# A change to a kernel

A Trainium2 kernel in Tile. Each change is traced through the code before it is run; then its result is given, and at the end why.

## The inputs

From the reference program:

~~~python
D_MODEL = 2048
BATCH = 1
SEQ = 512
DEPTH = 1
HEAD_DIM = 64
MIX_WIDTH = D_MODEL
SWA_WIDTH = 3 * MIX_WIDTH // 8
SWA_HEADS = SWA_WIDTH // HEAD_DIM
SWA_KV_HEADS = SWA_HEADS // 3
SWA_GROUP = SWA_HEADS // SWA_KV_HEADS
WINDOW = 128
SWA_BLOCK = 128
REL_BUCKETS = 32
REL_MAX_DIST = 128
GLA_WIDTH = 3 * MIX_WIDTH // 8
GLA_HEADS = 4
GLA_DV = GLA_WIDTH // GLA_HEADS
GLA_DK = GLA_DV // 2
GLA_LOWRANK = 16
GLA_CHUNK = 64
GATE_NORMALIZER = 16.0
GATE_LOG_MIN = -1.0
SB_WIDTH = MIX_WIDTH - SWA_WIDTH - GLA_WIDTH
SB_HEADS = SB_WIDTH // HEAD_DIM
SB_BLOCK = 128
D_FF = 4 * D_MODEL
RMS_EPS = 1e-6
NEG_INF = -1e30
PROJ_SIZES = (
    SWA_WIDTH, SWA_KV_HEADS * HEAD_DIM, SWA_KV_HEADS * HEAD_DIM,
    GLA_HEADS * GLA_DK, GLA_HEADS * GLA_DK, GLA_WIDTH, GLA_WIDTH, GLA_LOWRANK,
    SB_WIDTH, SB_WIDTH, SB_WIDTH,
)
PROJ_WIDTH = sum(PROJ_SIZES)
kernel_name = 'hybrid_swa_gla_stickbreak_block'
_drawn_inputs = setup_inputs
def setup_inputs(seed: int = 0) -> dict:
    key = jax.random.key(seed)
    ks = jax.random.split(key, 15)
    f32 = jnp.float32
    def nrm(k, shape, scale):
        return jax.random.normal(k, shape, f32) * scale
    def gain(k, shape):
        return 1.0 + 0.05 * jax.random.normal(k, shape, f32)
    return {
        'x': nrm(ks[0], (BATCH, SEQ, D_MODEL), 1.0),
        'norm_mix': gain(ks[1], (DEPTH, D_MODEL)),
        'w_in': nrm(ks[2], (DEPTH, D_MODEL, PROJ_WIDTH), D_MODEL ** -0.5),
        'swa_sinks': nrm(ks[3], (DEPTH, SWA_HEADS), 0.5),
        'rel_bias': nrm(ks[4], (REL_BUCKETS, SWA_HEADS), 0.5),
        'gla_gate_w': nrm(ks[5], (DEPTH, GLA_LOWRANK, GLA_HEADS * GLA_DK), GLA_LOWRANK ** -0.5),
        'gla_gate_b': nrm(ks[6], (DEPTH, GLA_HEADS * GLA_DK), 0.1),
        'gla_norm': gain(ks[7], (DEPTH, GLA_DV)),
        'swa_out_norm': gain(ks[8], (DEPTH, SWA_WIDTH)),
        'sb_out_norm': gain(ks[9], (DEPTH, SB_WIDTH)),
        'w_out': nrm(ks[10], (DEPTH, MIX_WIDTH, D_MODEL), MIX_WIDTH ** -0.5),
        'norm_mlp': gain(ks[11], (DEPTH, D_MODEL)),
        'w_mlp_in': nrm(ks[12], (DEPTH, D_MODEL, D_FF), D_MODEL ** -0.5),
        'w_mlp_out': nrm(ks[13], (DEPTH, D_FF, D_MODEL), D_FF ** -0.5),
        'norm_final': gain(ks[14], (D_MODEL,)),
    }
def setup_inputs(seed=0):
    import zlib
    import numpy as np
    out = dict(_drawn_inputs(seed))
    spreads = {}
    factors = {'swa_sinks': 5.782,
     'gla_gate_b': 4.081,
     'gla_norm': 10.212,
     'sb_out_norm': 7.697,
     'swa_out_norm': 4.263,
     'norm_mlp': 2.99}
    for name, (base, spread) in spreads.items():
        noise = np.random.default_rng([zlib.crc32(name.encode()), seed]).standard_normal(out[name].shape)
        drawn = base * np.exp(spread * noise) if base else spread * noise
        out[name] = __import__('jax').numpy.asarray(drawn.astype(out[name].dtype))
    for name, factor in factors.items():
        out[name] = (out[name] * factor).astype(out[name].dtype)
    return out
~~~

## The kernel

This version passes the check below.

~~~python
import math
from contextlib import ExitStack, nullcontext
import numpy as np
import concourse.bass as bass
import concourse.tile as tile
from concourse import mybir
from concourse._compat import with_exitstack
F32 = mybir.dt.float32
F32R = mybir.dt.float32r
BF16 = mybir.dt.bfloat16
I32 = mybir.dt.int32
AF = mybir.ActivationFunctionType
ALU = mybir.AluOpType
AX = mybir.AxisListType
P = 128
SEQ = 512
NT = SEQ // P
DM = 2048
DFF = 8192
HD = 64
SWA_H = 12
SWA_KV = 4
GLA_H = 4
DK = 96
DV = 192
LR = 16
SB_H = 8
EPS = 1e-6
NEG = -1e30
O_AQ, O_AK, O_AV = 0, 768, 1024
O_BQ, O_BK, O_BV, O_BR, O_LR = 1280, 1664, 2048, 2816, 3584
O_CQ, O_CK, O_CV = 3600, 4112, 4624
def host_constants():
    f = np.float32
    c = np.zeros((P, 4 * P + 2), f)
    i = np.arange(P)
    same = (i[:, None] // 64) == (i[None, :] // 64)
    c[:, 0:P] = np.eye(P, dtype=f)
    c[:, P : 2 * P] = ((i[:, None] <= i[None, :]) & same).astype(f)
    c[:, 2 * P : 3 * P] = ((i[:, None] > i[None, :]) & same).astype(f)
    c[:, 3 * P] = i < 64
    c[:, 3 * P + 1] = i >= 64
    c[:, 3 * P + 2 :] = np.where(i[None, :] >= i[:, None], f(NEG), f(0))
    dist = 255 - np.arange(384)
    inside = (dist >= 0) & (dist < 128)
    d = np.clip(dist, 0, 127)
    ratio = np.log(np.maximum(d, 1).astype(f) / f(16)) / f(math.log(128 / 16))
    large = np.minimum(16 + (ratio * f(16)).astype(np.int32), 31)
    bucket = np.where(d < 16, d, large)
    oh = np.zeros((33, 384), f)
    oh[bucket[inside], np.nonzero(inside)[0]] = 1
    oh[32] = np.where(inside, f(0), f(NEG))
    return c, oh
@with_exitstack
def trunk(ctx, tc, x, norm_mix, w_in, sinks, rel_bias, gate_w, gate_b, gla_norm,
          swa_norm, sb_norm, w_out, norm_mlp, w1, w2, norm_final, hconst, honehot, out):
    nc = tc.nc
    V, S, G, T = nc.vector, nc.scalar, nc.gpsimd, nc.tensor
    S.preload_act_table_set("natural_log_exp_and_others")
    cst = ctx.enter_context(tc.tile_pool(name="cst", bufs=1))
    wp = ctx.enter_context(tc.tile_pool(name="wp", bufs=2))
    tp4 = ctx.enter_context(tc.tile_pool(name="tp4", bufs=4))
    sm = ctx.enter_context(tc.tile_pool(name="sm", bufs=4))
    dp = ctx.enter_context(tc.tile_pool(name="dp", bufs=1, space=bass.MemoryType.DRAM))
    pg = ctx.enter_context(tc.tile_pool(name="pg", bufs=4, space=bass.MemoryType.PSUM))
    pz = ctx.enter_context(tc.tile_pool(name="pz", bufs=4, space=bass.MemoryType.PSUM))
    def bcast(src, n, parts=P):
        return src.rearrange("(o n) -> o n", o=1).broadcast_to([parts, n])
    ident = cst.tile([P, P], F32, name="ident")
    nc.sync.dma_start(ident, hconst[:, 0:P])
    mhalf = cst.tile([P, 4], F32, name="mhalf")
    V.memset(mhalf, -0.5)
    def rsqrt_mean(ss, n, width):
        v = sm.tile([P, n], F32, tag=f"v{n}", name="v")
        V.tensor_scalar(out=v, in0=ss, scalar1=1.0 / width, scalar2=EPS, op0=ALU.mult, op1=ALU.add)
        r = sm.tile([P, n], F32, tag=f"r{n}", name="r")
        G.tensor_tensor(out=r, in0=v, in1=mhalf[:, :n], op=ALU.pow)
        return r
    def split_psum(ps_ap, hi_ap, lo_ap):
        S.activation(hi_ap, ps_ap, AF.Copy)
        V.tensor_tensor(out=lo_ap, in0=ps_ap, in1=hi_ap.bitcast(F32), op=ALU.subtract)
    def weights(segs, first=True):
        parts = []
        with tc.high_priority() if first else nullcontext():
            raw = wp.tile([P, 4, 512], F32, tag="raw", name="raw", bufs=2)
            c = 0
            for ap in segs:
                w = ap.shape[1]
                nc.sync.dma_start(raw[:, :, c : c + w], ap.rearrange("(k p) n -> p k n", p=P))
                c += w
            for half in range(2):
                part = raw[:, 2 * half : 2 * half + 2]
                hi = wp.tile([P, 2, 512], F32R, tag="whi", name="whi", bufs=3)
                lo = wp.tile([P, 2, 512], F32R, tag="wlo", name="wlo", bufs=3)
                S.activation(hi, part, AF.Copy)
                V.tensor_tensor(out=lo, in0=part, in1=hi.bitcast(F32), op=ALU.subtract)
                parts.append((hi, lo))
        return parts
    def products(ps, stat, mov, first, last):
        (sh, sl), (mh, ml) = stat, mov
        T.matmul(ps, lhsT=sh, rhs=mh, start=first, stop=False)
        T.matmul(ps, lhsT=sh, rhs=ml, start=False, stop=False)
        T.matmul(ps, lhsT=sl, rhs=mh, start=False, stop=last)
    def gemm_block(groups, acts, orient, evac, ahead=None):
        banks = []
        ng = len(groups)
        for gi, segs in enumerate(groups):
            wt = ahead(gi) if ahead else weights(segs)
            ah, al = acts[gi]
            for j in range(4):
                if gi == 0:
                    banks.append(pg.tile([P, 512], F32, tag="acc", name="acc"))
                js = slice(j * P, (j + 1) * P)
                for k in range(4):
                    wh, wl = wt[k // 2]
                    kk = k % 2
                    first = gi == 0 and k == 0
                    last = gi == ng - 1 and k == 3
                    if orient == "A":
                        products(banks[j], (ah[:, k, js], al[:, k, js]), (wh[:, kk], wl[:, kk]), first, last)
                    else:
                        products(banks[j], (wh[:, kk, js], wl[:, kk, js]), (ah[:, k], al[:, k]), first, last)
                if gi == ng - 1:
                    evac(j, banks[j])
    ph1 = ExitStack()
    hp = ph1.enter_context(tc.tile_pool(name="hp", bufs=4, side="right"))
    p0 = ph1.enter_context(tc.tile_pool(name="p0", bufs=1))
    ps = ph1.enter_context(tc.tile_pool(name="ps", bufs=1))
    p1 = ph1.enter_context(tc.tile_pool(name="p1", bufs=1))
    def new_h(name):
        return (hp.tile([P, 4, 512], F32R, tag="hh", name=name + "h"),
                hp.tile([P, 4, 512], F32R, tag="hl", name=name + "l"))
    def t4k(name, shape):
        return tp4.tile(list(shape), F32, tag="t", name=name)
    def sa(name, shape=(P, 512), dt=F32):
        return ps.tile(list(shape), dt, tag="sa", name=name, bufs=6)
    def sb(name, shape=(P, 384), dt=F32):
        return p0.tile(list(shape), dt, tag="sb", name=name, bufs=6)
    def own(tag, bufs, name, shape=(P, 512), dt=F32):
        pool = ps if tag in ("raw2", "qkh", "v", "bias") else p0 if tag in ("bqk", "bv", "ob") else p1
        return pool.tile(list(shape), dt, tag=tag, name=name, bufs=bufs)
    def raw2(name):
        return own("raw2", 3, name)
    def qkh(name, shape=(P, 512), dt=F32):
        return own("qkh", 6, name, shape, dt)
    def stage(name):
        return own("stage", 3, name)
    def values(name):
        return own("v", 2, name, (P, NT, HD))
    def junk():
        return tp4.tile([P, 512], BF16, tag="junk", name="junk", bufs=2)
    def kgroups(cols):
        return [[w_in[g * 512 : (g + 1) * 512, a:b] for a, b in cols] for g in range(4)]
    gT = cst.tile([P, 16], F32, name="gT")
    nc.sync.dma_start(gT, norm_mix)
    hT = [new_h(f"hT{q}") for q in range(4)]
    ssq = sm.tile([P, NT, 4], F32, tag="ssq", name="ssq")
    cv_groups = kgroups([(O_CV, O_CV + 512)])
    cv_weights = {}
    for q in range(4):
        xs = []
        for t in range(NT):
            xt = [raw2] * 3 + [qkh] * 6 + [stage] * 3 + [sa] * 4
            xt = xt[4 * q + t]("xt")
            nc.sync.dma_start(xt, x[t * P : (t + 1) * P, q * 512 : (q + 1) * 512])
            xs.append(xt)
        if q < 2:
            cv_weights[q] = weights(cv_groups[q], False)
        for a in range(4):
            tp = pz.tile([P, 512], F32, tag="z", name="tp")
            for t in range(NT):
                T.transpose(out=tp[:, t * P : (t + 1) * P], in_=xs[t][:, a * P : (a + 1) * P], identity=ident)
            g = gT[:, 4 * q + a : 4 * q + a + 1]
            S.activation(hT[q][0][:, a], tp, AF.Copy, scale=g)
            V.scalar_tensor_tensor(out=hT[q][1][:, a], in0=tp, scalar=g, in1=hT[q][0][:, a].bitcast(F32),
                                   op0=ALU.mult, op1=ALU.subtract)
        for t in range(NT):
            S.activation(junk(), xs[t], AF.Square, accum_out=ssq[:, t, q : q + 1])
    ss4 = sm.tile([P, NT], F32, tag="ss4", name="ss4")
    V.reduce_sum(ss4, ssq, axis=AX.X)
    rt = cst.tile([P, NT], F32, name="rt")
    V.tensor_copy(rt, rsqrt_mean(ss4, NT, DM))
    R = p1.tile([P, SEQ], F32, name="R")
    ones = p1.tile([P, P], F32, name="ones")
    V.memset(ones, 1.0)
    def spread_rows():
        rp_ = pz.tile([P, 512], F32, tag="z", name="rps")
        for t in range(NT):
            diag = sb("diag", (P, P))
            V.tensor_scalar_mul(diag, ident, rt[:, t : t + 1])
            T.matmul(rp_[:, t * P : (t + 1) * P], lhsT=ones, rhs=diag, start=True, stop=True)
        V.tensor_copy(R, rp_)
    dmix = {k: dp.tile([SEQ, w], F32, name=f"dmix{k}") for k, w in ((1536, 512), (0, 512), (512, 256), (768, 256), (1024, 512))}
    ev = [0]
    def scale_out(dst, src, scale):
        ev[0] += 1
        if ev[0] % 2:
            S.activation(dst, src, AF.Copy, scale=scale)
        else:
            V.tensor_scalar_mul(dst, src, scale)
    def copy_out(dst, src):
        ev[0] += 1
        if ev[0] % 2:
            S.copy(dst, src)
        else:
            V.tensor_copy(dst, src)
    def ev_rows(dst):
        def f(j, ps):
            tl = stage("rows")
            scale_out(tl, ps, rt[:, j : j + 1])
            nc.sync.dma_start(dst(j), tl)
        return f
    def ev_cols(dst):
        def f(j, ps):
            tl = stage("cols")
            V.tensor_tensor(out=tl, in0=ps, in1=R, op=ALU.mult)
            nc.sync.dma_start(dst[j], tl)
        return f
    def pipeline(items, stages, between=None):
        state = [dict() for _ in items]
        for step in range(len(items) + len(stages) - 1):
            if between and step in between:
                between[step]()
            for si in range(len(stages) - 1, -1, -1):
                k = step - si
                if 0 <= k < len(items):
                    stages[si](state[k], *items[k])
    QS = HD ** -0.5
    dcv = dp.tile([SEQ, 512], F32, name="dcv")
    dcq, dck = ([dp.tile([P, SEQ], F32, name=f"{n}{j}") for j in range(4)] for n in ("dcq", "dck"))
    def cv_ahead(gi):
        return cv_weights[gi] if gi in cv_weights else weights(cv_groups[gi])
    gemm_block(cv_groups, hT, "A", ev_rows(lambda j: dcv[j * P : (j + 1) * P]), cv_ahead)
    spread_rows()
    con = p1.tile([P, 2 * P + 2], F32, name="con")
    nc.sync.dma_start(con, hconst[:, P : 3 * P + 2])
    tri = con[:, 0:P]
    later = con[:, P : 2 * P]
    ind = con[:, 2 * P : 2 * P + 2]
    negf = sb("negf", (P, P))
    nc.sync.dma_start(negf, hconst[:, 3 * P + 2 :])
    identb = p0.tile([P, P], BF16, name="identb")
    negb = p0.tile([P, P], BF16, name="negb")
    V.tensor_copy(identb, ident)
    V.tensor_copy(negb, negf)
    sinkb = ps.tile([P, SWA_H], F32, name="sinkb")
    nc.sync.dma_start(sinkb, bcast(sinks, SWA_H))
    ggla = p1.tile([P, DV], F32, name="ggla")
    nc.sync.dma_start(ggla, bcast(gla_norm, DV))
    gw2 = p1.tile([33, 384], F32, name="gw2")
    nc.sync.dma_start(gw2[0:16], gate_w)
    nc.sync.dma_start(gw2[16:32], gate_w)
    nc.sync.dma_start(gw2[32:33], gate_b.rearrange("(o n) -> o n", o=1))
    rb = p1.tile([33, SWA_H], F32, name="rb")
    nc.sync.dma_start(rb[0:32], rel_bias)
    V.memset(rb[32:33], 1.0)
    oh = sa("oh", (33, 384))
    nc.sync.dma_start(oh, honehot)
    bps = pz.tile([P, 512], F32, tag="z", name="bps")
    T.matmul(bps[:SWA_H, :384], lhsT=rb, rhs=oh, start=True, stop=True)
    bv_sb = sa("bv_sb", (SWA_H, 384))
    V.tensor_copy(bv_sb, bps[:SWA_H, :384])
    bdram = dp.tile([SWA_H, P, 384], F32, name="bdram")
    nc.sync.dma_start(bdram, bv_sb.rearrange("h (o c) -> h o c", o=1).broadcast_to([SWA_H, P, 384]))
    gemm_block(kgroups([(O_CQ, O_CQ + 512)]), hT, "W", ev_cols(dcq))
    gemm_block(kgroups([(O_CK, O_CK + 512)]), hT, "W", ev_cols(dck))
    def twice(src):
        raw = raw2("raw2")
        for u in range(2):
            nc.sync.dma_start(raw[u * HD : (u + 1) * HD], src)
        return raw
    def split_q(raw):
        qh = qkh("qh", dt=F32R)
        S.activation(qh, raw, AF.Copy, scale=QS)
        hi = slice(HD, P)
        V.scalar_tensor_tensor(out=qh[hi], in0=raw[hi], scalar=QS, in1=qh[hi].bitcast(F32),
                               op0=ALU.mult, op1=ALU.subtract)
        return qh
    def split_k(raw):
        kh = qkh("kh", dt=F32R)
        kl = qkh("kl", (HD, 512), F32R)
        S.activation(kh, raw, AF.Copy)
        V.tensor_tensor(out=kl, in0=raw[:HD], in1=kh[:HD].bitcast(F32), op=ALU.subtract)
        return kh, kl
    def qk(z, qh, qs, k, ks, last=True):
        kh, kl = k
        T.matmul(z, lhsT=qh[:, qs], rhs=kh[:, ks], start=True, stop=False, skip_group_check=True)
        T.matmul(z, lhsT=qh[:HD, qs], rhs=kl[:, ks], start=False, stop=last, skip_group_check=True)
    hd, oC = {}, {}
    oc = [t4k("oc", (P, 2, 512)) for _ in range(2)]
    def sb_load(st, h, i):
        if i == 0:
            rows = slice(h % 2 * HD, h % 2 * HD + HD)
            v = values("cv")
            hd[h] = [twice(dcq[h // 2][rows]), twice(dck[h // 2][rows]), v]
            nc.sync.dma_start(v, dcv[:, h * HD : (h + 1) * HD].rearrange("(j p) d -> p j d", p=P))
    def sb_split(st, h, i):
        if i == 0:
            q, k, v = hd[h]
            hd[h] = split_q(q), split_k(k), v
    def sb_logits(st, h, i):
        n = (i + 1) * P
        m = max(n, 256)
        z = st["z"] = pz.tile([P, 512], F32, tag="z", name="z")
        qh, k, _ = hd[h]
        qk(z[:, :m], qh, slice(i * P, n), k, slice(0, m), False)
        T.matmul(z[:, i * P : n], lhsT=identb, rhs=negb, start=False, stop=True, skip_group_check=True)
        e = st["e"] = sa("e")
        S.activation(e[:, :n], z[:, :n], AF.Abs)
        S.activation(e[:, :n], e[:, :n], AF.Exp, scale=-1.0)
        S.activation(e[:, :n], e[:, :n], AF.Ln, bias=1.0)
    def sb_weights(st, h, i):
        n = (i + 1) * P
        z, e = st["z"], st["e"]
        V.scalar_tensor_tensor(out=e[:, :n], in0=z[:, :n], scalar=0.0, in1=e[:, :n], op0=ALU.max, op1=ALU.add)
        c = st["c"] = sa("c")
        rev = slice(n - 1, None, -1)
        V.tensor_tensor_scan(out=c[:, rev], data0=e[:, rev], data1=e[:, rev],
                             initial=0.0, op0=ALU.add, op1=ALU.bypass)
        V.tensor_tensor(out=c[:, :n], in0=z[:, :n], in1=c[:, :n], op=ALU.subtract)
        S.activation(c[:, :n], c[:, :n], AF.Exp)
    def sb_transpose(st, h, i):
        n = (i + 1) * P
        tp = pz.tile([P, 512], F32, tag="z", name="wtp")
        for j in range(i + 1):
            T.transpose(out=tp[:, j * P : (j + 1) * P], in_=st["c"][:, j * P : (j + 1) * P], identity=ident)
        wT = st["wT"] = sa("wT")
        copy_out(wT[:, :n], tp[:, :n])
    def sb_values(st, h, i):
        u = h % 2
        if i == 0 and u == 0:
            oC[h // 2] = pz.tile([P, 512], F32, tag="z", name="oC")
        o = oC[h // 2]
        c = i * P + u * HD
        for j in range(i + 1):
            T.matmul(o[:, c : c + HD], lhsT=st["wT"][:, j * P : (j + 1) * P], rhs=hd[h][2][:, j],
                     start=(i == 0 and u == 0 and j == 0), stop=(i == NT - 1 and u == 1 and j == i),
                     skip_group_check=True)
        if u == 1 and i == NT - 1:
            for a in range(2):
                copy_out(oc[a][:, :, h // 2 * P : (h // 2 + 1) * P],
                         o[:, a * 256 : (a + 1) * 256].rearrange("p (i c) -> p i c", i=2))
    pipeline([(h, i) for h in range(SB_H) for i in range(NT)],
             [sb_load, sb_split, sb_logits, sb_weights, sb_transpose, sb_values])
    gsb = sa("gsb")
    nc.sync.dma_start(gsb, bcast(sb_norm, 512))
    ss = sm.tile([P, NT], F32, tag="ss4", name="ss4")
    for i in range(NT):
        S.activation(junk(), oc[i // 2][:, i % 2], AF.Square, accum_out=ss[:, i : i + 1])
    r = rsqrt_mean(ss, NT, 512)
    for i in range(NT):
        o = oc[i // 2][:, i % 2]
        V.scalar_tensor_tensor(out=o, in0=o, scalar=r[:, i : i + 1], in1=gsb, op0=ALU.mult, op1=ALU.mult)
        nc.sync.dma_start(dmix[1536][i * P : (i + 1) * P], o)
    dsil = [dp.tile([P, 768], F32, name=f"dsil{t}") for t in range(NT)]
    dav = dp.tile([SEQ, 256], F32, name="dav")
    def silu_rows(j, ps, c0):
        n = ps.shape[1]
        b, e = own("bqk", 3, "br", (P, 384))[:, :n], own("bv", 3, "sil", (P, 384))[:, :n]
        V.tensor_scalar_mul(b, ps, rt[:, j : j + 1])
        S.activation(e, b, AF.Abs)
        S.activation(e, e, AF.Exp, scale=-1.0)
        S.activation(e, e, AF.Ln, bias=1.0)
        V.scalar_tensor_tensor(out=e, in0=b, scalar=0.0, in1=e, op0=ALU.min, op1=ALU.subtract)
        S.activation(e, e, AF.Exp)
        V.tensor_tensor(out=e, in0=b, in1=e, op=ALU.mult)
        nc.sync.dma_start(dsil[j][:, c0 : c0 + n], e)
    def ev_avr(j, ps):
        a = own("avst", 1, "av", (P, 256))
        S.activation(a, ps[:, :256], AF.Copy, scale=rt[:, j : j + 1])
        nc.sync.dma_start(dav[j * P : (j + 1) * P], a)
        silu_rows(j, ps[:, 256:], 0)
    gemm_block(kgroups([(O_AV, O_AV + 256), (O_BR, O_BR + 256)]), hT, "A", ev_avr)
    def ev_br(j, ps):
        for u in range(2):
            silu_rows(j, ps[:, u * 256 : (u + 1) * 256], 256 + u * 256)
    gemm_block(kgroups([(O_BR + 256, O_BR + 768)]), hT, "A", ev_br)
    lraw = sa("lraw", (P, 16, LR))
    nc.sync.dma_start(lraw, w_in[:, O_LR : O_LR + LR].rearrange("(k p) n -> p k n", p=P))
    lsp = sa("lsp", (P, 16, 2 * LR), F32R)
    S.activation(lsp[:, :, 0:LR], lraw, AF.Copy)
    V.tensor_tensor(out=lsp[:, :, LR:], in0=lraw, in1=lsp[:, :, 0:LR].bitcast(F32), op=ALU.subtract)
    lps = pz.tile([P, 512], F32, tag="z", name="lps")
    for k in range(16):
        ah, al = hT[k // 4]
        T.matmul(lps[: 2 * LR], lhsT=lsp[:, k], rhs=ah[:, k % 4], start=(k == 0), stop=False)
        T.matmul(lps[: 2 * LR], lhsT=lsp[:, k], rhs=al[:, k % 4], start=False, stop=(k == 15))
    blr = p1.tile([33, 512], F32, tag="blr", name="blr")
    V.memset(blr[32:33], 1.0)
    V.tensor_tensor(out=blr[0:32], in0=lps[0:32], in1=R[0:32], op=ALU.mult)
    dbc = [[dp.tile([P, 512], F32, name=f"dbc{i}{t}") for t in range(NT)] for i in range(3)]
    def b_block(i):
        gemm_block(kgroups([(O_BQ + i * 512, O_BQ + (i + 1) * 512)]), hT, "A", ev_rows(lambda j: dbc[i][j]))
    b_block(0)
    b_block(1)
    def b_rows(tag, name, t, c0):
        tl = own(tag, 3, name, (P, 384))
        a = 0
        while a < 384:
            i, c = divmod(c0 + a, 512)
            n = min(384 - a, 512 - c)
            nc.sync.dma_start(tl[:, a : a + n], dbc[i][t][:, c : c + n])
            a += n
        return tl
    trim = tri.bitcast(I32).rearrange("p (o q) -> p o q", o=1).broadcast_to([P, 4, P])
    gst = [None]
    def gl_load(st, t):
        st["bq"], st["bk"] = b_rows("bqk", "bq", t, 0), b_rows("bqk", "bk", t, 384)
    def gl_gates(st, t):
        ts = slice(t * P, (t + 1) * P)
        zp = pz.tile([P, 512], F32, tag="z", name="gate")
        T.matmul(zp[:, :384], lhsT=blr[:, ts], rhs=gw2, start=True, stop=True)
        g = sb("g")
        S.activation(g, zp[:, :384], AF.Abs)
        S.activation(g, g, AF.Exp, scale=-1.0)
        S.activation(g, g, AF.Ln, bias=1.0)
        V.scalar_tensor_tensor(out=g, in0=zp[:, :384], scalar=0.0, in1=g, op0=ALU.min, op1=ALU.subtract)
        V.tensor_scalar(out=g, in0=g, scalar1=1.0 / 16.0, scalar2=-1.0, op0=ALU.mult, op1=ALU.max)
        bp = pz.tile([P, 512], F32, tag="z", name="bcum")
        T.matmul(bp[:, :384], lhsT=tri, rhs=g, start=True, stop=True)
        qd, ki, ke = st["qd"], st["ki"], st["ke"] = sb("qd"), sb("ki"), sb("ke")
        S.activation(qd, bp[:, :384], AF.Exp)
        S.activation(ki, bp[:, :384], AF.Exp, scale=-1.0)
        V.scalar_tensor_tensor(out=qd, in0=st["bq"], scalar=DK ** -0.5, in1=qd, op0=ALU.mult, op1=ALU.mult)
        G.tensor_tensor(out=ki, in0=st["bk"], in1=ki, op=ALU.mult)
        lp = pz.tile([P, 512], F32, tag="z", name="blater")
        T.matmul(lp[:, :384], lhsT=later, rhs=g, start=True, stop=True)
        for h in range(GLA_H):
            T.matmul(lp[:DK, 384 + 2 * h : 386 + 2 * h], lhsT=g[:, h * DK : (h + 1) * DK], rhs=ind, start=True, stop=True)
        S.activation(ke, lp[:, :384], AF.Exp)
        dec = st["dec"] = sm.tile([P, 8], F32, tag="dec", name="dec")
        S.activation(dec[:DK], lp[:DK, 384:392], AF.Exp)
        G.tensor_tensor(out=ke, in0=st["bk"], in1=ke, op=ALU.mult)
    def gl_scores(st, t):
        if t:
            load_v(st, t)
        for nm in ("qd", "ki"):
            tp = pz.tile([P, 512], F32, tag="z", name="gtp")
            for h in range(GLA_H):
                T.transpose(out=tp[:DK, h * P : (h + 1) * P], in_=st[nm][:, h * DK : (h + 1) * DK], identity=ident)
            dT = st[nm + "T"] = t4k("dT", (P, 512))
            copy_out(dT[:DK], tp[:DK])
        sp = pz.tile([P, 512], F32, tag="z", name="sp")
        for h in range(GLA_H):
            hs = slice(h * P, (h + 1) * P)
            T.matmul(sp[:, hs], lhsT=st["kiT"][:DK, hs], rhs=st["qdT"][:DK, hs], start=True, stop=True)
        sc = st["sc"] = sa("sc")
        G.memset(sc, 0.0)
        V.copy_predicated(sc.rearrange("p (h q) -> p h q", q=P), trim, sp.rearrange("p (h q) -> p h q", q=P))
    def load_v(st, t):
        st["bv"] = b_rows("bv", "bva", t, 768), b_rows("bv", "bvb", t, 1152)
    def gl_values(st, t):
        if t == 0:
            load_v(st, t)
        prev = []
        ke, dec, qdT, sc = (st[n] for n in ("ke", "dec", "qdT", "sc"))
        for c in range(2):
            state = gst[0]
            prev.append(state)
            if t == NT - 1 and c == 1:
                break
            cs = slice(c * 64, c * 64 + 64)
            new = tp4.tile([DK, 768], F32, tag="t1", name="st", bufs=2)
            for pr, vt in enumerate(st["bv"]):
                dsp = pz.tile([P, 512], F32, tag="z", name="dsp")
                for u in range(2):
                    h = 2 * pr + u
                    us = slice(u * DV, (u + 1) * DV)
                    T.matmul(dsp[:DK, us], lhsT=ke[cs, h * DK : (h + 1) * DK], rhs=vt[cs, us], start=True, stop=True)
                for u in range(2):
                    h = 2 * pr + u
                    hv = slice(h * DV, (h + 1) * DV)
                    us = slice(u * DV, (u + 1) * DV)
                    if state is None:
                        V.tensor_copy(new[:, hv], dsp[:DK, us])
                    else:
                        V.scalar_tensor_tensor(out=new[:, hv], in0=state[:, hv], scalar=dec[:DK, 2 * h + c : 2 * h + c + 1],
                                               in1=dsp[:DK, us], op0=ALU.mult, op1=ALU.add)
            gst[0] = new
        ssb = sm.tile([P, GLA_H], F32, tag="ssb", name="ssb")
        ob = []
        for pr, vt in enumerate(st["bv"]):
            o = pz.tile([P, 512], F32, tag="z", name="oB")
            for u in range(2):
                h = 2 * pr + u
                us = slice(u * DV, (u + 1) * DV)
                hv = slice(h * DV, (h + 1) * DV)
                T.matmul(o[:, us], lhsT=sc[:, h * P : (h + 1) * P], rhs=vt[:, us], start=(u == 0), stop=False,
                         skip_group_check=True)
                for c in range(2):
                    if prev[c] is not None:
                        cs = slice(c * 64, c * 64 + 64)
                        T.matmul(o[cs, us], lhsT=qdT[:DK, h * P + c * 64 : h * P + c * 64 + 64], rhs=prev[c][:, hv],
                                 start=False, stop=(u == 1 and c == 1), skip_group_check=True)
            for u in range(2):
                h = 2 * pr + u
                S.activation(junk()[:, :DV], o[:, u * DV : (u + 1) * DV], AF.Square, accum_out=ssb[:, h : h + 1])
            obp = own("ob", 3, "ob", (P, 384))
            V.tensor_copy(obp, o[:, :384])
            ob.append(obp)
        st["ob"], st["r"] = ob, rsqrt_mean(ssb, GLA_H, DV)
        st["sil"] = own("gsil", 1, "sil", (P, 768))
        nc.sync.dma_start(st["sil"], dsil[t])
    def gl_out(st, t):
        ts = slice(t * P, (t + 1) * P)
        for h in range(GLA_H):
            a = st["ob"][h // 2][:, h % 2 * DV : h % 2 * DV + DV]
            V.scalar_tensor_tensor(out=a, in0=a, scalar=st["r"][:, h : h + 1], in1=ggla, op0=ALU.mult, op1=ALU.mult)
        for pr in range(2):
            a = st["ob"][pr]
            G.tensor_tensor(out=a, in0=a, in1=st["sil"][:, pr * 384 : (pr + 1) * 384], op=ALU.mult)
        nc.sync.dma_start(dmix[768][ts], st["ob"][0][:, :256])
        nc.sync.dma_start(dmix[1024][ts, :128], st["ob"][0][:, 256:])
        nc.sync.dma_start(dmix[1024][ts, 128:], st["ob"][1])
    pipeline([(t,) for t in range(NT)], [gl_load, gl_gates, gl_scores, gl_values, gl_out],
             {3: lambda: b_block(2)})
    daqk = [[dp.tile([P, SEQ], F32, name=f"daqk{half}{j}") for j in range(4)] for half in range(2)]
    def aqk_block(half):
        gemm_block(kgroups([(O_AQ + 384 * half, O_AQ + 384 * half + 384), (O_AK + 128 * half, O_AK + 128 * half + 128)]),
                   hT, "W", ev_cols(daqk[half]))
    aqk_block(0)
    oa = [t4k("oa", (P, 768)) for _ in range(NT)]
    kv, qb, sw, oA = {}, {}, {}, {}
    def sw_load(st, h, ip):
        if ip:
            return
        g = h // 3
        blk = daqk[h // 6]
        if h % 3 == 0:
            v = values("av")
            kv[g] = [twice(blk[3][g % 2 * HD : (g % 2 + 1) * HD]), v]
            nc.sync.dma_start(v, dav[:, g * HD : (g + 1) * HD].rearrange("(j p) d -> p j d", p=P))
        bias = own("bias", 2, "bias", (P, 256))
        bsrc = bdram[h]
        nc.sync.dma_start(bias, bass.AP(bsrc.tensor, bsrc.offset + P - 1, [[383, P], [1, 256]]))
        qb[h] = [twice(blk[h % 6 // 2][h % 2 * HD : (h % 2 + 1) * HD]), bias]
    def sw_split(st, h, ip):
        if ip:
            return
        g = h // 3
        if h % 3 == 0:
            kv[g][0] = split_k(kv[g][0])
        qb[h][0] = split_q(qb[h][0])
    def sw_logits(st, h, ip):
        if h % 2 == 0 and ip == 0:
            sw[h // 2] = [sm.tile([P, NT, 2], F32, tag=n, name=n, bufs=3) for n in ("mx", "nm", "den")]
        mx, nm, den = sw[h // 2]
        qh, bias = qb[h]
        z = pz.tile([P, 512], F32, tag="z", name="z")
        L = st["L"] = sa("L")
        for u in range(2):
            i = 2 * ip + u
            k0 = max(i - 1, 0) * P
            qk(z[:, u * 256 : (u + 1) * 256], qh, slice(i * P, (i + 1) * P), kv[h // 3][0], slice(k0, k0 + 256))
        for u in range(2):
            i = 2 * ip + u
            n = 256 if i else P
            us = slice(u * 256, u * 256 + n)
            V.tensor_tensor_reduce(out=L[:, us], in0=z[:, us], in1=bias[:, 256 - n :], scale=1.0,
                                   scalar=sinkb[:, h : h + 1], op0=ALU.add, op1=ALU.max,
                                   accum_out=mx[:, i, h % 2 : h % 2 + 1])
        ii = slice(2 * ip, 2 * ip + 2)
        V.tensor_scalar_mul(nm[:, ii, h % 2], mx[:, ii, h % 2], -1.0)
    def sw_probs(st, h, ip):
        mx, nm, den = sw[h // 2]
        hu = slice(h % 2, h % 2 + 1)
        for u in range(2):
            i = 2 * ip + u
            us = slice(u * 256, u * 256 + (256 if i else P))
            S.activation(st["L"][:, us], st["L"][:, us], AF.Exp, bias=nm[:, i, hu], accum_out=den[:, i, hu])
    def sw_transpose(st, h, ip):
        pool, tag = (pz, "z") if h < 7 else (pg, "acc")
        tp = pool.tile([P, 512], F32, tag=tag, name="ptp")
        pT = st["pT"] = sa("pT")
        for u in range(2):
            for j in range(2 if ip + u else 1):
                s = u * 256 + j * P
                T.transpose(out=tp[:, s : s + P], in_=st["L"][:, s : s + P], identity=ident)
        if ip:
            copy_out(pT, tp)
        else:
            copy_out(pT[:, :P], tp[:, :P])
            copy_out(pT[:, 256:], tp[:, 256:])
    def sw_values(st, h, ip):
        hu, hq = h % 2, h // 2
        if hu == 0 and ip == 0:
            oA[hq] = pz.tile([P, 512], F32, tag="z", name="oA")
        o = oA[hq]
        v = kv[h // 3][1]
        for u in range(2):
            i = 2 * ip + u
            c = i * P + hu * HD
            for j in range(2 if i else 1):
                s = u * 256 + j * P
                T.matmul(o[:, c : c + HD], lhsT=st["pT"][:, s : s + P], rhs=v[:, max(i - 1, 0) + j],
                         start=(hu == 0 and i == 0 and j == 0), stop=(hu == 1 and i == NT - 1 and j == 1),
                         skip_group_check=True)
        if hu == 0 or ip == 0:
            return
        mx, nm, den = sw[hq]
        es = sm.tile([P, NT, 2], F32, tag="es", name="es")
        pair = sinkb[:, h - 1 : h + 1].rearrange("p (o a) -> p o a", o=1).broadcast_to([P, NT, 2])
        V.tensor_tensor(out=es, in0=pair, in1=mx, op=ALU.subtract)
        S.activation(es, es, AF.Exp)
        V.tensor_tensor(out=es, in0=es, in1=den, op=ALU.add)
        V.reciprocal(es, es)
        for i in range(NT):
            V.tensor_tensor(out=oa[i][:, hq * P : (hq + 1) * P].rearrange("p (a d) -> p a d", a=2),
                            in0=o[:, i * P : (i + 1) * P].rearrange("p (a d) -> p a d", a=2),
                            in1=es[:, i].rearrange("p (a o) -> p a o", o=1).broadcast_to([P, 2, HD]), op=ALU.mult)
    pipeline([(h, ip) for h in range(SWA_H) for ip in range(2)],
             [sw_load, sw_split, sw_logits, sw_probs, sw_transpose, sw_values],
             {12: lambda: aqk_block(1)})
    gswa = [sa("gswa", (P, 384)) for _ in range(2)]
    for c in range(2):
        nc.sync.dma_start(gswa[c], bcast(swa_norm[c * 384 : (c + 1) * 384], 384))
    ss = sm.tile([P, NT, 2], F32, tag="ss8", name="ss8")
    for i in range(NT):
        for c in range(2):
            S.activation(junk()[:, :384], oa[i][:, c * 384 : (c + 1) * 384], AF.Square, accum_out=ss[:, i, c : c + 1])
    ssr = sm.tile([P, NT], F32, tag="ss4", name="ss4")
    V.reduce_sum(ssr, ss, axis=AX.X)
    r = rsqrt_mean(ssr, NT, 768)
    for i in range(NT):
        for c in range(2):
            o = oa[i][:, c * 384 : (c + 1) * 384]
            V.scalar_tensor_tensor(out=o, in0=o, scalar=r[:, i : i + 1], in1=gswa[c], op0=ALU.mult, op1=ALU.mult)
        nc.sync.dma_start(dmix[0][i * P : (i + 1) * P], oa[i][:, :512])
        nc.sync.dma_start(dmix[512][i * P : (i + 1) * P], oa[i][:, 512:])
    ph1.close()
    s1 = ctx.enter_context(tc.tile_pool(name="s1", bufs=16, side="right", reuse_waits="tile"))
    s2 = ctx.enter_context(tc.tile_pool(name="s2", bufs=14, side="right", reuse_waits="tile"))
    rp = ctx.enter_context(tc.tile_pool(name="rp", bufs=2, reuse_waits="tile"))
    def slot(pool, name, shape, dt=F32):
        return pool.tile(list(shape), dt, tag="s", name=name)
    nbank = [0]
    def bank(name):
        ring = [(pg, "acc")] * 4 + [(pz, "z")] * 4
        pool, tag = ring[nbank[0] % 8]
        nbank[0] += 1
        return pool.tile([P, 512], F32, tag=tag, name=name)
    def add(out_, a, b, eng=G):
        eng.tensor_tensor(out=out_, in0=a, in1=b, op=ALU.add)
    def sub(out_, a, b, eng=G):
        eng.tensor_tensor(out=out_, in0=a, in1=b, op=ALU.subtract)
    ORDER = ("A11", "S1", "S2", "A12", "S3", "S4", "A22")
    ORDER0 = ("A11", "A12", "S1", "S2", "S4", "S3", "A22")
    def t_operands(quad, order):
        b11, b12, b21, b22 = ([quad(i, j, h) for h in range(2)] for i in (1, 2) for j in (1, 2))
        shape = [P, b11[0].shape[1], b11[0].shape[2]]
        def diff(o, a, b):
            for h in range(2):
                sub(o[h], a[h], b[h])
        t1 = []
        src = {"A11": b11, "S1": t1, "S2": b11, "A12": b21, "S3": b12, "S4": b22, "A22": b21}
        for p in order:
            with tc.high_priority():
                if p == "A11":
                    t1.extend(tp4.tile(shape, F32, tag="t1", name="t1", bufs=2) for _ in range(2))
                    diff(t1, b12, b11)
                    diff(b12, b22, b12)
                elif p == "S1":
                    diff(b11, b22, t1)
                elif p == "A22":
                    diff(b21, b21, b11)
                res = []
                for half in src[p]:
                    hi = wp.tile(shape, F32R, tag="whi", name="whi", bufs=3)
                    lo = wp.tile(shape, F32R, tag="wlo", name="wlo", bufs=3)
                    S.activation(hi, half, AF.Copy)
                    V.tensor_tensor(out=lo, in0=half, in1=hi.bitcast(F32), op=ALU.subtract)
                    res.append((hi, lo))
            yield p, res
    def raw_tiles(srcs):
        res = []
        with tc.high_priority():
            for i, ap in enumerate(srcs):
                raw = (wp, rp)[i // 2].tile([P, 4, 512], F32, tag="raw", name="raw", bufs=2)
                nc.sync.dma_start(raw, ap.rearrange("(k p) n -> p k n", p=P))
                res.append(raw)
        return res
    def strassen(quad, sops, mm, nb, after, order=ORDER, before=None):
        X = Y = Z = None
        for p, wt in t_operands(quad, order):
            if before:
                before(p)
            if p == "A11":
                X = dst = [bank("X") for _ in range(nb)]
            elif p == "S1":
                Z = dst = [bank("Z") for _ in range(nb)]
            elif p == "A12":
                Y = dst = [bank("Y") for _ in range(nb)]
            else:
                dst = Z if p == "S4" else X
            for h in range(2):
                mm(dst, sops[p], wt[h], h, h == 0 and p in ("A11", "S1", "A12"))
            after(p, X, Y, Z)
    def row_group(acc, sops, wsrc, k1, k2, done=None):
        for np_ in range(2):
            raws = raw_tiles([wsrc[k : k + 512, n * 1024 + np_ * 512 : n * 1024 + np_ * 512 + 512]
                              for k in (k1, k2) for n in range(2)])
            def quad(i, j, h):
                return raws[2 * (i - 1) + j - 1][:, 2 * h : 2 * h + 2]
            def mm(dst, s, wt, h, start):
                (sh, sl, _), (wh, wl) = s, wt
                for u in range(2):
                    us = slice(u * P, (u + 1) * P)
                    for k in range(2):
                        kc = 2 * h + k
                        T.matmul(dst[u], lhsT=sh[:, kc, us], rhs=wh[:, k], start=start and k == 0, stop=False, skip_group_check=True)
                        T.matmul(dst[u], lhsT=sh[:, kc, us], rhs=wl[:, k], start=False, stop=False, skip_group_check=True)
                        T.matmul(dst[u], lhsT=sl[:, kc, us], rhs=wh[:, k], start=False, stop=h == 1 and k == 1, skip_group_check=True)
            def after(p, X, Y, Z):
                todo = {"A11": (X, 0, 0), "S1": (Z, 1, 1), "S2": (X, 0, 1), "A12": (Y, 0, 0),
                        "S3": (X, 1, 1), "S4": (Z, 0, 1), "A22": (X, 1, 0)}[p]
                bk, th, nh = todo
                for u in range(2):
                    a = acc[2 * th + u][nh][:, np_ * 512 : np_ * 512 + 512]
                    V.tensor_tensor(out=a, in0=bk[u], in1=a, op=ALU.add)
                if done:
                    done(p, np_)
            strassen(quad, sops, mm, 2, after)
    places = [s1] * 8 + [s2] * 3
    def new_op():
        pool = places.pop(0)
        return slot(pool, "sh", (P, 4, 256), F32R), slot(pool, "sl", (P, 4, 256), F32R), pool
    def will_free(*names_ops):
        places.extend(op[2] for op in names_ops)
    def split_bank(ps, hi, lo):
        S.activation(hi, ps, AF.Copy)
        V.tensor_tensor(out=lo, in0=ps, in1=hi.bitcast(F32), op=ALU.subtract)
    def nat_transpose(nat, op, u):
        ps = bank("tp")
        for k in range(4):
            T.transpose(out=ps[:, k * P : (k + 1) * P], in_=nat[:, k * P : (k + 1) * P], identity=ident)
        us = slice(u * P, (u + 1) * P)
        split_bank(ps.rearrange("p (k q) -> p k q", q=P), op[0][:, :, us], op[1][:, :, us])
    def load_acc(src):
        rows = []
        for t in range(NT):
            rows.append([slot(s2, "acc", (P, 1024)) for _ in range(2)])
            for nh in range(2):
                nc.sync.dma_start(rows[t][nh], src(t, nh))
        return rows
    def s_operands(a, put, spare, eng, order=ORDER):
        def each(f, o, x, y):
            for u, tiles in enumerate(zip(o, x, y)):
                f(*tiles, eng[u % len(eng)])
        t = []
        for p in order:
            if p == "S1":
                each(sub, a[1, 1], a[1, 1], a[2, 1])
                each(add, a[2, 1], a[2, 1], a[2, 2])
            elif p == "S2":
                t.extend(spare())
                each(sub, t, a[2, 2], a[1, 1])
            elif p == "S4":
                each(sub, a[1, 2], a[1, 2], t)
            put(p, {"A11": a[1, 1], "S1": a[2, 1], "S2": t, "A12": a[1, 2], "S3": a[1, 1],
                    "S4": a[1, 2], "A22": a[2, 2]}[p])
            yield p
    QUADS = ((1, 1), (2, 1), (2, 2), (1, 2))
    def mixed_operands(k1, k2, tile_=lambda n: tp4.tile([P, 2, 512], F32, tag="t", name=n)):
        a, sops = {}, {}
        for i, j in QUADS:
            n = tile_("nat")
            k0, c0 = (k1, k2)[j - 1], 0
            while c0 < 512:
                src = dmix[k0 + c0]
                w = src.shape[1]
                nc.sync.dma_start(n[:, :, c0 : c0 + w], src[(i - 1) * 256 : i * 256].rearrange("(u p) c -> p u c", p=P))
                c0 += w
            a[i, j] = [n]
        def put(name, tiles):
            op = sops[name] = new_op()
            for u in range(2):
                nat_transpose(tiles[0][:, u], op, u)
        list(s_operands(a, put, lambda: [tile_("nat")], (V,)))
        will_free(*(sops[p] for p in ORDER))
        return sops
    sops = mixed_operands(1536, 1024, lambda n: slot(s2, n, (P, 2, 512)))
    acc = load_acc(lambda t, nh: x[t * P : (t + 1) * P, nh * 1024 : (nh + 1) * 1024])
    row_group(acc, sops, w_out, 1536, 1024)
    sops = mixed_operands(0, 512)
    dx2 = [[dp.tile([P, 1024], F32, name=f"dx2{t}{nh}") for nh in range(2)] for t in range(NT)]
    gml = []
    for nh in range(2):
        g = tp4.tile([P, 1024], F32, tag="t", name="gml")
        nc.sync.dma_start(g, bcast(norm_mlp[nh * 1024 : (nh + 1) * 1024], 1024))
        gml.append(g)
    up_ops = {}
    xsq = [sm.tile([P, 4], F32, tag="ssq4", name="xsq") for _ in range(NT)]
    quad = {(th + 1, nh + 1): [acc[2 * th + u][nh] for u in range(2)] for th in range(2) for nh in range(2)}
    places.extend([s2] * 3)
    def put2(name, tiles):
        ops = up_ops[name] = [new_op(), new_op()]
        for u in range(2):
            for h in range(2):
                nat_transpose(tiles[u][:, h * 512 : (h + 1) * 512], ops[h], u)
    def norm_rows(th):
        for u in range(2):
            t = 2 * th + u
            ss = sm.tile([P, 1], F32, tag="ss", name="ss")
            V.reduce_sum(ss, xsq[t], axis=AX.X)
            r = rsqrt_mean(ss, 1, DM)
            for nh in range(2):
                q = quad[th + 1, nh + 1]
                dst = q[u]
                if (th, nh) == (1, 0):
                    dst = tp4.tile([P, 1024], F32, tag="t", name="hn")
                V.scalar_tensor_tensor(out=dst, in0=q[u], scalar=r, in1=gml[nh], op0=ALU.mult, op1=ALU.mult)
                q[u] = dst
    FINAL = {"A12": (0, 0), "S3": (1, 1), "S4": (0, 1), "A22": (1, 0)}
    def squares(sq, p, np_):
        if p in FINAL:
            th, nh = FINAL[p]
            for u in range(2):
                t = 2 * th + u
                junk = tp4.tile([P, 512], BF16, tag="junk", name="junk", bufs=2)
                S.activation(junk, acc[t][nh][:, np_ * 512 : np_ * 512 + 512], AF.Square,
                             accum_out=sq[t][:, 2 * np_ + nh : 2 * np_ + nh + 1])
    def x2_done(p, np_):
        squares(xsq, p, np_)
        if p in FINAL:
            th, nh = FINAL[p]
            for u in range(2):
                t = 2 * th + u
                cs = slice(np_ * 512, np_ * 512 + 512)
                nc.sync.dma_start(dx2[t][nh][:, cs], acc[t][nh][:, cs])
        if np_ == 1 and p == "S4":
            norm_rows(0)
    row_group(acc, sops, w_out, 0, 512, x2_done)
    up_gen = s_operands(quad, put2, lambda: [acc[2 + u][0] for u in range(2)], (V, G), ORDER0)
    def up_operand(p):
        assert next(up_gen) == p
        if p == "A12":
            norm_rows(1)
    NG = DFF // 1024
    da = [dp.tile([1024, SEQ], F32, name=f"da{g}") for g in range(NG)]
    for b in range(DFF // 512):
        raws = raw_tiles([w1[k * 512 : (k + 1) * 512, b * 512 : (b + 1) * 512] for k in range(4)])
        def wquad(i, j, h):
            return raws[2 * (i - 1) + h][:, :, (j - 1) * 256 : j * 256]
        def mm(dst, s, wt, h, start):
            (sh, sl, _), (wh, wl) = s[h], wt
            for j in range(2):
                js = slice(j * P, (j + 1) * P)
                o = dst[0][:, j * 256 : (j + 1) * 256]
                for k in range(4):
                    T.matmul(o, lhsT=wh[:, k, js], rhs=sh[:, k], start=start and j == 0 and k == 0, stop=False, skip_group_check=True)
                    T.matmul(o, lhsT=wh[:, k, js], rhs=sl[:, k], start=False, stop=False, skip_group_check=True)
                    T.matmul(o, lhsT=wl[:, k, js], rhs=sh[:, k], start=False, stop=h == 1 and k == 3, skip_group_check=True)
        ot = [tp4.tile([P, 2, 512], F32, tag="t", name="ot") for _ in range(2)]
        def view(th, nh):
            return ot[nh][:, :, th * 256 : (th + 1) * 256]
        def finish(th, nh):
            v = view(th, nh)
            G.tensor_tensor(out=v, in0=v, in1=v, op=ALU.mult)
        def after(p, X, Y, Z):
            bk = {"S1": Z, "S4": Z, "A12": Y}.get(p, X)[0].rearrange("p (j q) -> p j q", j=2)
            th, nh, first = {"A11": (0, 0, 1), "S1": (1, 1, 1), "S2": (0, 1, 1), "A12": (0, 0, 0),
                             "S3": (1, 1, 0), "S4": (0, 1, 0), "A22": (1, 0, 1)}[p]
            v = view(th, nh)
            if p == "A22":
                S.activation(v, bk, AF.Relu)
            elif first:
                S.copy(v, bk)
            else:
                V.tensor_tensor(out=v, in0=bk, in1=v, op=ALU.add)
                S.activation(v, v, AF.Relu)
            if not first or p == "A22":
                finish(th, nh)
        strassen(wquad, up_ops, mm, 1, after, *((ORDER0, up_operand) if b == 0 else ()))
        for nh in range(2):
            r0 = b % 2 * 512 + nh * 256
            nc.sync.dma_start(da[b // 2][r0 : r0 + 256].rearrange("(j p) q -> p j q", p=P), ot[nh])
    fsq = [sm.tile([P, 4], F32, tag="ssq4", name="fsq") for _ in range(NT)]
    gfin = []
    def finish_rows(t):
        ss = sm.tile([P, 1], F32, tag="ss", name="ss")
        V.reduce_sum(ss, fsq[t], axis=AX.X)
        r = rsqrt_mean(ss, 1, DM)
        for nh in range(2):
            V.scalar_tensor_tensor(out=acc[t][nh], in0=acc[t][nh], scalar=r, in1=gfin[nh], op0=ALU.mult, op1=ALU.mult)
            nc.sync.dma_start(out[t * P : (t + 1) * P, nh * 1024 : (nh + 1) * 1024], acc[t][nh])
    def y_done(p, np_):
        squares(fsq, p, np_)
        if np_ == 1 and p in ("S4", "A22"):
            th = 0 if p == "S4" else 1
            for u in range(2):
                finish_rows(2 * th + u)
    will_free(*(op for p in ORDER for op in up_ops[p]))
    del places[11:]
    def down_operands(g):
        a, sops = {}, {}
        for i, j in QUADS:
            if g == 0 and j == 2:
                v = slot(s2, "av", (P, 4, 256))
            else:
                v = tp4.tile([P, 4, 256], F32, tag="t", name="av")
            k0 = (j - 1) * 512
            nc.sync.dma_start(v, da[g][k0 : k0 + 512, (i - 1) * 256 : i * 256].rearrange("(k p) q -> p k q", p=P))
            a[i, j] = [v]
        def put(name, tiles):
            op = sops[name] = new_op()
            S.activation(op[0], tiles[0], AF.Copy)
            V.tensor_tensor(out=op[1], in0=tiles[0], in1=op[0].bitcast(F32), op=ALU.subtract)
        list(s_operands(a, put, lambda: [tp4.tile([P, 4, 256], F32, tag="t", name="av")], (G,)))
        will_free(*(sops[p] for p in ORDER))
        return sops
    for g in range(NG):
        sops = down_operands(g)
        if g == 0:
            acc = load_acc(lambda t, nh: dx2[t][nh])
        if g == NG - 1:
            for nh in range(2):
                gt = slot(s2, "gfin", (P, 1024))
                nc.sync.dma_start(gt, bcast(norm_final[nh * 1024 : (nh + 1) * 1024], 1024))
                gfin.append(gt)
        row_group(acc, sops, w2, g * 1024, g * 1024 + 512, y_done if g == NG - 1 else None)
_INS = ['x', 'norm_mix', 'w_in', 'swa_sinks', 'rel_bias', 'gla_gate_w', 'gla_gate_b', 'gla_norm',
        'swa_out_norm', 'sb_out_norm', 'w_out', 'norm_mlp', 'w_mlp_in', 'w_mlp_out', 'norm_final']
def kernel(**inputs):
    import concourse.bacc as _bacc
    from concourse.bass_utils import run_bass_kernel_spmd as _run
    nc = _bacc.Bacc("TRN2", target_bir_lowering=False, num_devices=1)
    arrays, args = {}, []
    def add(name, a):
        arrays[name] = a
        args.append(nc.dram_tensor(name, a.shape, mybir.dt.from_np(a.dtype), kind="ExternalInput").ap())
    for name in _INS:
        a = np.ascontiguousarray(inputs[name])
        if name not in ("rel_bias", "norm_final"):
            a = a[0]
        if name == "norm_mix":
            a = a.reshape(16, P).T
        add(f"in_{name}", np.ascontiguousarray(a))
    c, oh = host_constants()
    add("const_masks", c)
    add("const_buckets", oh)
    args.append(nc.dram_tensor("out", (SEQ, DM), F32, kind="ExternalOutput").ap())
    with tile.TileContext(nc, schedule_with_timeline_sim=True) as tc:
        trunk(tc, *args)
    r = _run(nc, [arrays], core_ids=[0])
    return np.asarray(r.results[0]["out"]).reshape(1, SEQ, DM)
~~~

## The check

Each version is built for the chip and then run in the instruction-level simulator with its race detector on. The run must end, and the outputs must be finite and agree with the reference within bounds. A version can fail by a data race, a semaphore race, a deadlock, NaN or inf, wrong values, a read of memory that it has not written, or a refusal by the build. The simulator fills memory that was never written with NaN and refuses most reads of bytes that still belong to an earlier tile. Tile gives a tile its slot at its first write; tiles of one tag take their slots in the order in which the code first writes them, while other ready work may be reordered; a deadlock over slots is found when the kernel is built.

## Change 1, to the kernel above

~~~diff
--- before.py
+++ after.py
@@ -629,7 +629,8 @@
         nc.sync.dma_start(dmix[512][i * P : (i + 1) * P], oa[i][:, 512:])
     ph1.close()
     s1 = ctx.enter_context(tc.tile_pool(name="s1", bufs=16, side="right", reuse_waits="tile"))
-    s2 = ctx.enter_context(tc.tile_pool(name="s2", bufs=14, side="right", reuse_waits="tile"))
+    s3 = ctx.enter_context(tc.tile_pool(name="s3", bufs=5, side="right", reuse_waits="tile"))
+    s2 = ctx.enter_context(tc.tile_pool(name="s2", bufs=9, side="right", reuse_waits="tile"))
     rp = ctx.enter_context(tc.tile_pool(name="rp", bufs=2, reuse_waits="tile"))
     def slot(pool, name, shape, dt=F32):
         return pool.tile(list(shape), dt, tag="s", name=name)
@@ -720,7 +721,7 @@
                 if done:
                     done(p, np_)
             strassen(quad, sops, mm, 2, after)
-    places = [s1] * 8 + [s2] * 3
+    places = [s1] * 8 + [s3] * 2 + [s2]
     def new_op():
         pool = places.pop(0)
         return slot(pool, "sh", (P, 4, 256), F32R), slot(pool, "sl", (P, 4, 256), F32R), pool
@@ -778,7 +779,7 @@
         list(s_operands(a, put, lambda: [tile_("nat")], (V,)))
         will_free(*(sops[p] for p in ORDER))
         return sops
-    sops = mixed_operands(1536, 1024, lambda n: slot(s2, n, (P, 2, 512)))
+    sops = mixed_operands(1536, 1024, lambda n: slot(s3, n, (P, 2, 512)))
     acc = load_acc(lambda t, nh: x[t * P : (t + 1) * P, nh * 1024 : (nh + 1) * 1024])
     row_group(acc, sops, w_out, 1536, 1024)
     sops = mixed_operands(0, 512)
@@ -791,7 +792,7 @@
     up_ops = {}
     xsq = [sm.tile([P, 4], F32, tag="ssq4", name="xsq") for _ in range(NT)]
     quad = {(th + 1, nh + 1): [acc[2 * th + u][nh] for u in range(2)] for th in range(2) for nh in range(2)}
-    places.extend([s2] * 3)
+    places.extend([s3] * 3)
     def put2(name, tiles):
         ops = up_ops[name] = [new_op(), new_op()]
         for u in range(2):
~~~

### Trace

1. Hunks in order.
 - Pool `s2` (14 slots) becomes `s3` (`bufs=5`) and `s2` (`bufs=9`), both right-side SBUF with `reuse_waits="tile"`. `slot` gives every tile tag "s".
 - `places` changes from `[s1] * 8 + [s2] * 3` to `[s1] * 8 + [s3] * 2 + [s2]`.
 - The nat tiles of the first `mixed_operands` move from `s2` to `s3`.
 - `places.extend([s2] * 3)` becomes `places.extend([s3] * 3)`.

2. Space. Every tile in these pools is 4 KiB per partition: `(P, 2, 512)`, `(P, 1024)` and `(P, 4, 256)` are each 1024 four-byte elements. 5 + 9 = 14 slots, so the total is unchanged and SBUF does not grow.

3. First `mixed_operands(1536, 1024, ...)`. Four `nat` tiles come from `QUADS` and one more from `spare()` at S2, which makes five `s3` slots of five. Do its operands fit? `new_op` pops seven times, all `s1`, two slots each: 14 of 16. `will_free` then appends seven `s1` entries, so `places` is [s1, s3, s3, s2, s1 x7]. Nothing waits here.

4. `acc = load_acc(...)`. `rows[t]` holds two tiles for each of four t: eight `s2` slots. With `bufs=9`, one slot stays free. The first `row_group` reads and writes these tiles in place and needs no further `s2` slot.

5. Second `mixed_operands(0, 512)`, whose nat tiles come from `tp4`. Pops by product in ORDER:
 - A11: `s1`, slots 15 and 16.
 - S1: `s3`, two slots; S2: `s3`, two slots. The five nat tiles are released after the transposes and differences of step 3, so these find room and leave one `s3` slot unused.
 - A12: `s2`, two slots.
 - S3, S4, A22: `s1`, reusing slots of the first product set as its readers finish.

6. Can A12 get both slots? `slot(pool, "sh", ...)` is first written by `split_bank`'s activation and takes the ninth `s2` slot. `slot(pool, "sl", ...)` is first written by the subtraction and needs a tenth. The pool has nine, eight of them held by `acc`. In the original, 8 + 3 x 2 = 14 filled `s2` exactly. Here three operands need six slots, four from `s3` and two from `s2`, so `s2` has to hold 10.

7. Could an `acc` tile be released before that write? Its later accesses are `after` in `row_group(acc, sops, w_out, 0, 512, x2_done)`, then `squares`, the `dx2` stores, `norm_rows`, `put2` and the up-stage differences. For rows th = 0, `FINAL["A12"] = (0, 0)` gives the last addition into `acc[0..1][0]`, and that reads bank Y, filled by matmuls with A12's `sl`. `norm_rows(0)` sums all of `xsq[t]`, the A12 columns included, so `acc[0..1][1]` waits for A12 as well.

8. Could rows th = 1 go first, since S1, S3 and A22 do not use Y directly? Their last uses come through `up_gen`. At S2, `each(sub, t, a[2, 2], a[1, 1])` reads `acc[2 + u][1]` and writes into `acc[2 + u][0]` (the `spare`), and `a[1, 1]` is a tile normalised by `norm_rows(0)`. Both pairs therefore stay live past A12's products. Reordering of ready work does not help, because these are data dependencies. All eight `acc` tiles are held.

9. The cycle: A12's `sl` waits for an `s2` slot; every `acc` release waits for work that depends on the A12 product; that product's matmul `lhsT=sl[:, kc, us]` waits for `sl`. No other tile sits in `s2` except A12's own `sh`, whose readers are the waiting subtraction itself and matmuls of that same product.

10. Remaining hunk: `places.extend([s3] * 3)` still gives 14 entries for the 14 up-stage pops (4 `s1` left, 7 freed, 3 appended), so `pop(0)` never meets an empty list. The code never gets that far in scheduling.

11. Forecast. Space and list lengths close. The slot count of step 6 does not, and steps 7 and 8 show that it holds on every schedule. The build should find the cycle over `s2` slots while allocating A12's low half, before any simulation, so no race or wrong value can come earlier.

Verdict before the run: it deadlocks (chance of passing: 3 in 100).

### Result

The version deadlocked.

~~~text
DeadlockException: Deadlock detected!
Tile raw_6200 (needed by I-6201, InstDMACopy from kernel.py::680) is waiting for a slot of tag 'raw' (without tag= or offset=, a tile's tag is its name) of pool 'wp' (bufs=2); all of that tag's slots are held by raw_5914, raw_5916.
Tile raw_6204 (needed by I-6205, InstDMACopy from kernel.py::680) is waiting for a slot of tag 'raw' (without tag= or offset=, a tile's tag is its name) of pool 'rp' (bufs=2); all of that tag's slots are held by raw_5918, raw_5920.
Tile sl_5834 (needed by I-5841, InstTensorTensor from kernel.py::732) is waiting for a slot of tag 's' of pool 's2' (bufs=9); all of that tag's slots are held by acc_5231, acc_5232, acc_5235, acc_5236, acc_5239, acc_5240, acc_5243, acc_5244, sh_5833.
Tile Z_5974 (needed by I-5976, InstMatmult from kernel.py::711) is waiting for a slot of tag 'acc' of pool 'pg' (bufs=4); all of that tag's slots are held by X_5936, X_5937, tp_5835, tp_5842.
Tile whi_6040 (needed by I-6042, InstActivation from kernel.py::671) is waiting for a slot of tag 'whi' (without tag= or offset=, a tile's tag is its name) of pool 'wp' (bufs=3); all of that tag's slots are held by whi_5966, whi_5970, whi_6036.
If the tiles on a line above must be live at the same time, raise bufs= for their tag or give some of them another tag.
  line 943, in kernel: with tile.TileContext(nc, schedule_with_timeline_sim=True) as tc:
~~~

## Why change 1 failed

Another version passed the same check. Against the failing version:

~~~diff
--- before.py
+++ after.py
@@ -629,8 +629,8 @@
         nc.sync.dma_start(dmix[512][i * P : (i + 1) * P], oa[i][:, 512:])
     ph1.close()
     s1 = ctx.enter_context(tc.tile_pool(name="s1", bufs=16, side="right", reuse_waits="tile"))
-    s3 = ctx.enter_context(tc.tile_pool(name="s3", bufs=5, side="right", reuse_waits="tile"))
-    s2 = ctx.enter_context(tc.tile_pool(name="s2", bufs=9, side="right", reuse_waits="tile"))
+    s3 = ctx.enter_context(tc.tile_pool(name="s3", bufs=6, side="right", reuse_waits="tile"))
+    s2 = ctx.enter_context(tc.tile_pool(name="s2", bufs=8, side="right", reuse_waits="tile"))
     rp = ctx.enter_context(tc.tile_pool(name="rp", bufs=2, reuse_waits="tile"))
     def slot(pool, name, shape, dt=F32):
         return pool.tile(list(shape), dt, tag="s", name=name)
@@ -721,7 +721,7 @@
                 if done:
                     done(p, np_)
             strassen(quad, sops, mm, 2, after)
-    places = [s1] * 8 + [s3] * 2 + [s2]
+    places = [s1] * 8 + [s3] * 3
     def new_op():
         pool = places.pop(0)
         return slot(pool, "sh", (P, 4, 256), F32R), slot(pool, "sl", (P, 4, 256), F32R), pool
@@ -792,7 +792,7 @@
     up_ops = {}
     xsq = [sm.tile([P, 4], F32, tag="ssq4", name="xsq") for _ in range(NT)]
     quad = {(th + 1, nh + 1): [acc[2 * th + u][nh] for u in range(2)] for th in range(2) for nh in range(2)}
-    places.extend([s3] * 3)
+    places.extend([s2] * 3)
     def put2(name, tiles):
         ops = up_ops[name] = [new_op(), new_op()]
         for u in range(2):
@@ -891,7 +891,7 @@
             for u in range(2):
                 finish_rows(2 * th + u)
     will_free(*(op for p in ORDER for op in up_ops[p]))
-    del places[11:]
+    places = [pool for pool in places if pool is not s2]
     def down_operands(g):
         a, sops = {}, {}
         for i, j in QUADS:
@@ -914,8 +914,9 @@
         if g == 0:
             acc = load_acc(lambda t, nh: dx2[t][nh])
         if g == NG - 1:
+            pool = places.pop(0)
             for nh in range(2):
-                gt = slot(s2, "gfin", (P, 1024))
+                gt = slot(pool, "gfin", (P, 1024))
                 nc.sync.dma_start(gt, bcast(norm_final[nh * 1024 : (nh + 1) * 1024], 1024))
                 gfin.append(gt)
         row_group(acc, sops, w2, g * 1024, g * 1024 + 512, y_done if g == NG - 1 else None)
~~~

The build stops at `sl_5834`, the low half of the fourth operand (A12) of `sops = mixed_operands(0, 512)`. The line `places = [s1] * 8 + [s3] * 2 + [s2]` gives that operand to `s2`, which has `bufs=9`. `load_acc` already holds eight of those slots and `sh_5833` takes the ninth. The message lists exactly these nine holders.

The `acc` tiles cannot leave first. `after` adds A12's product into `acc`, and `norm_rows(0)` needs its squares. That product's matmuls read `sl`, so the release waits for the tile that waits for the release. The waits on `raw`, `Z_5974` and `whi_6040` are most likely work queued behind the same stall.

The deciding rule is slot arithmetic from the code, confirmed by the message: 8 + 2 = 10 tiles live in 9 slots. In the passing kernel the pool of 14 held 8 + 6.

The repair cures it. `[s3] * 3` sends S1, S2 and A12 to `s3`, whose `bufs=6` holds their six tiles, and `s2` with `bufs=8` holds only the eight `acc` tiles at this point. The line `places.extend([s2] * 3)` also moves three later up-stage operands out of `s3`.

On a chip. The build stops while the instructions are being ordered, so no program exists and nothing reaches a chip.

The trace in hindsight. Steps 6 to 9 decided it: the ninth slot goes to `sh`, the tenth tile is `sl`, and the holders match the message. The message shows all eight `acc` tiles still held at the stall, as the data dependencies of steps 7 and 8 require.

Step 10 is true in what it states, that `pop(0)` never meets an empty list, but it counts list entries and not slots. The 14 entries include five for `s3` (two freed, three appended), which is ten slots against `bufs=5`, and `up_ops` keeps all its operands through every block of `w1`. That second shortage was missed and not run, since the build stopped earlier. The passing version has three `s3` operands there, six tiles in six slots. Step 11's "Space and list lengths close" omits the same count.

To carry over. When a slot pool is split in two, recount the live tiles for each new pool at every stage that draws from the list of places, two slots per operand plus the long-lived accumulators; an unchanged total of slots or list entries does not show that each pool suffices.
